# A change to a kernel

A Trainium2 kernel in raw Bass. Each change is traced through the code before it is run; then its result is given, and at the end why.

## The inputs

From the reference program:

~~~python
D_MODEL = 1024
BATCH = 1
SEQ = 256
DEPTH = 2
DEC_BATCH = 8
DEC_SEQ = 1
PAST_LEN = 2048
PAGE_SIZE = 128
N_EVEN = (DEPTH + 1) // 2
N_ODD = DEPTH // 2
SSD_HEAD_DIM = 64
SSD_HEADS = 16
D_SSD = SSD_HEADS * SSD_HEAD_DIM
SSD_GROUPS = 4
SSD_HEADS_PER_GROUP = SSD_HEADS // SSD_GROUPS
SSD_STATE = 128
SSD_CONV = 4
SSD_CHUNK = 128
SSD_CONV_DIM = D_SSD + 2 * SSD_GROUPS * SSD_STATE
DT_MIN = 0.001
DT_MAX = 0.1
GMLP_CHUNK = 128
GMLP_GROUPS = 8
D_GMLP = D_MODEL
GMLP_GROUP_DIM = D_GMLP // GMLP_GROUPS
IN_DIM = D_SSD + SSD_CONV_DIM + SSD_HEADS + 2 * D_GMLP
MIX_DIM = D_SSD + D_GMLP
D_CONF = D_MODEL
CONF_KERNEL = 31
D_FF = 2816
N_EXPERTS = 8
TOP_K = 2
RMS_EPS = 1e-6
LN_EPS = 1e-5
kernel_name = "hybrid_ssd_gmlp_conformer_moe_step"
~~~

The reference program's inputs, by name, type and shape:

~~~text
x_prompt: float32 [1, 256, 1024]
x_sample: float32 [8, 1, 1024]
state_ssm: float32 [1, 8, 16, 64, 128]
state_ssd_conv: float32 [1, 8, 3, 2048]
state_conf_conv: float32 [1, 8, 30, 1024]
norm_mix_even: float32 [1, 1024]
w_in_even: float32 [1, 1024, 5136]
ssd_conv_w: float32 [1, 4, 2048]
ssd_conv_b: float32 [1, 2048]
ssd_dt_bias: float32 [1, 16]
ssd_a_log: float32 [1, 16]
ssd_d: float32 [1, 16]
ssd_norm: float32 [1, 1024]
gmlp_ln_g: float32 [1, 1024]
gmlp_ln_b: float32 [1, 1024]
gmlp_w_s: float32 [1, 8, 128, 128]
gmlp_b_s: float32 [1, 8, 128]
w_out_even: float32 [1, 2048, 1024]
norm_ffn_even: float32 [1, 1024]
ffn_w_gate: float32 [1, 1024, 2816]
ffn_w_up: float32 [1, 1024, 2816]
ffn_w_down: float32 [1, 2816, 1024]
norm_mix_odd: float32 [1, 1024]
conf_w1: float32 [1, 1024, 2048]
conf_b1: float32 [1, 2048]
conf_dw_w: float32 [1, 31, 1024]
conf_dw_b: float32 [1, 1024]
conf_ln_g: float32 [1, 1024]
conf_ln_b: float32 [1, 1024]
conf_w2: float32 [1, 1024, 1024]
conf_b2: float32 [1, 1024]
norm_ffn_odd: float32 [1, 1024]
moe_router: float32 [1, 1024, 8]
moe_w_gate: float32 [1, 8, 1024, 2816]
moe_w_up: float32 [1, 8, 1024, 2816]
moe_w_down: float32 [1, 8, 2816, 1024]
final_norm: float32 [1024]
~~~

## The kernel

This version passes the check below. Parts that the changes do not touch are left out, as marked.

~~~python
from contextlib import ExitStack
import concourse.bass as bass
from concourse import mybir
F32 = mybir.dt.float32
I32 = mybir.dt.int32
ALU = mybir.AluOpType
ACT = mybir.ActivationFunctionType
AX = mybir.AxisListType
P = 128
D = 1024
DC = D // P
TP = 256
TS = 8
T = TP + TS
BLK = 3
# ... lines 16 to 18 left out
HD = 64
# ... lines 20 to 23 left out
EXP = 8
# ... lines 25 to 50 left out
    for r in range(2):
        for b0, b1 in SEGS:
            nb, q0 = b1 - b0, 0
            while q0 < P:
                j, at = divmod(P * b0 + nb * q0, CUT)
                q1 = min(P, q0 + (CUT - at) // nb)
                out.append((3 * r + j, 0, P, r, P * b0, nb, q0, q1, at))
                q0 = q1
    return out
EXITS = {cap: exits(cap) for cap in (64, 96, P)}
def turns(cap):
    if cap == 64:
        return [(UP_BANKS[64][k], k + 1, 0) for k in range(4)]
    if cap == 96:
        return [(6, 1, 0), (7, 3, 0)] + [(k, 4 + k, 0) for k in range(4)]
    return [(0, 2, 0), (1, 4, 0), (2, 6, 0), (6, 8, 0), (7, 10, 0), (3, 12, 0), (0, 6, 1), (1, 12, 2)]
TURNS = {cap: turns(cap) for cap in (64, 96, P)}
TURNS_FIRST = {64: 2, 96: 3, P: 6}
TURNS_OF_DOWN = {64: (1, 2, 3, 4), 96: (3, 4, 5, 6), P: (5, 5, 6, 8)}
def piece_table():
    cols = [2816] * DOWNS + [D * (b1 - b0) for b0, b1 in SEGS for _ in range(2)]
    placed, last, at = [], [], 0
    for n in cols * EXP:
        at = at if at + n <= RING_COLS else 0
        over = [m for m, (a, b) in enumerate(placed) if a < at + n and at < b]
        last.append(max(over + [len(placed) - RING_PIECES, -1]))
        placed.append((at, at + n))
        at += n
    item = range(PIECES * STATIC, PIECES * EXP)
    within = [max((m - item[0] for m in item if m < n and placed[m][0] < placed[n][1] and placed[n][0] < placed[m][1]),
# ... lines 81 to 87 stand in the diff
FPLAIN = 2
PAIRS = FC - FPLAIN
OUT_SUMS = (("s1", 0), "t1", ("s1", 1), ("s1", 2), ("s3", 0), "t3", ("s2", 0), "t2", "t4", ("s4", 0), ("c11", 0),
            ("c11", 1), ("c11", 2), ("s3", 1), ("s2", 1), ("s4", 1), ("s3", 2), ("s2", 2), ("s4", 2), ("s1", 3),
            ("s3", 3), ("s2", 3), ("s4", 3))
OUT_SUM = {name: n + 1 for n, name in enumerate(OUT_SUMS)}
FSUMS = len(OUT_SUMS)
KEPT = 5
FSIDE = 12
FH = FC // 2
TH = T // 2
KC = 31
PE_CHUNKS = (4, 5, 6, 7)
DVE_CHUNKS = (0, 1, 2, 3)
TAPS_BETWEEN = 15
MEANS_AFTER = ((), (0, 4), (1, 5), (6, 7, 2, 3))
TG = 8
CB = 32
REPL = TP + 4 * (TG - 1)
ITEMS = 1 + EXP * XROUNDS
LOADS = FF // 256
RMS_EPS = 1e-6
LN_EPS = 1e-5
NEG_BIG = -1e30
PARAMS = (("norm_mix_even", 8), ("ssd_conv_b", 16), ("ssd_norm", 8), ("gmlp_ln_g", 8), ("gmlp_ln_b", 8),
          ("norm_ffn_even", 8), ("norm_mix_odd", 8), ("conf_b1", 16), ("conf_dw_b", 8), ("conf_ln_g", 8),
          ("conf_ln_b", 8), ("conf_b2", 8), ("norm_ffn_odd", 8))
COL = {}
for _name, _n in PARAMS:
    COL[_name] = sum(n for _, n in PARAMS[:len(COL)])
# ... lines 118 to 229 left out
        item["gather"] = use(4, 5)
        out.append(item)
    return out
USES = bank_uses()
STEP4 = USES[EXP]["start"][0] - USES[EXP - 1]["start"][0]
STEP5 = USES[EXP]["start"][1] - USES[EXP - 1]["start"][1]
EXIT_BASE = [sum(len(EXITS[SEQ_CAP[k]]) for k in range(s)) for s in range(EXP)]
TURN_BASE = [sum(len(TURNS[SEQ_CAP[k]]) for k in range(s)) for s in range(EXP)]
FULL_BASE = [sum(FULLS[SEQ_CAP[k]] for k in range(s)) for s in range(EXP)]
XEXITS, XTURNS, XFULLS = len(EXITS[SEQ_CAP[STATIC]]), len(TURNS[SEQ_CAP[STATIC]]), FULLS[SEQ_CAP[STATIC]]
def build(nc, i, o):
    TILES = psum_tiles()
    NUM = {name: n for n, (name, _) in enumerate(TILES)}
    RING = 7
    ctx = ExitStack()
    with ctx:
        def sb(name, cols, dt=F32, parts=P):
            return ctx.enter_context(nc.sbuf_tensor(name, [parts, cols], dt))
        sems = {}
        def sem(name):
            if name not in sems:
                sems[name] = ctx.enter_context(nc.semaphore(name))
            return sems[name]
        for _, drained in TILES:
            for s, _ in drained:
                sem(s)
        both = sb("both", 32256 + 20800)
        big = both[:, 0:32256]
        ring = big[:, 0:24576]
        sBC = big[0:TS, 25600:26624]
        bstile = big[:, 26624:27648]
# ... lines 261 to 267 stand in the diff
        ident = sb("ident", P)
        ones = sb("ones", P)
        par = sb("par", 512)
        iota = sb("iota", P)
        iota64 = sb("iota64", P)
        rstd = sb("rstd", T)
        muS = sb("muS", T)
        eps = sb("eps", 3)
        row16 = sb("row16", 16, parts=1)
        region = both[:, 32256:32256 + 20800]
        def reg(at, n):
            return region[:, at:at + n]
        rawt = reg(0, XBC * (T + 3))
        raw = rawt.rearrange("p (c t) -> p c t", c=XBC)
        BCr = reg(0, 2048).rearrange("p (s n) -> p s n", s=2)
        t2 = reg(2048, 1024)
        t3 = reg(3072, 1024)
        xct = reg(4272, XBC * T)
        xc = xct.rearrange("p (c t) -> p c t", c=XBC)
        GV = reg(8496, DC * T).rearrange("p (c t) -> p c t", c=DC)
        SQ0 = GV
        dtp = GV[:, 0, :]
        st = reg(10608, 4096).rearrange("p (b c n) -> p b c n", b=4, c=DC)
        xtk = reg(10608, 3072).rearrange("p (k d) -> p k d", k=BLK)
        wsT = reg(14704, 1024)
        cbuf = reg(15728, 384).rearrange("p (c k) -> p c k", c=XBC)
        small = reg(16112, 464)
        dtx, dtm, dta, adt = (small[:, 48 * k:48 * k + 48] for k in range(4))
        ncs = small[:, 192:224]
        tot = small[:, 224:256]
        wend = small[:, 256:288]
# ... lines 299 to 333 left out
        BCS = [BCr[:, :, 0:512], BCr[:, :, 512:1024], scr(0, 1024).rearrange("p (s n) -> p s n", s=2),
               big[:, 24576:25600].rearrange("p (s n) -> p s n", s=2)]
# ... lines 336 to 339 left out
        HT = reg(0, FC * T).rearrange("p (f t) -> p f t", f=FC)
        FSUM = [at.rearrange("p (i c m) -> p i c m", i=4, c=DC // 2) for at in (reg(7920, 2048), Ht[:, 0:2048])]
        FX = reg(16160, 4 * (DC // 2) * TH).rearrange("p (i c t) -> p i c t", i=4, c=DC // 2)
        DSUM = [reg(at, FH * P).rearrange("p (c m) -> p c m", c=FH) for at in (18272, 7920, 12192, 16160)]
        DX = [ring[:, at:at + FH * TH].rearrange("p (c t) -> p c t", c=FH) for at in (4692, 0, 1452, 2904)]
        OX1, OX3, OX2, OX4 = [reg(at, DC * TH).rearrange("p (c t) -> p c t", c=DC) for at in (14704, 1024, 2080, 3136)]
        block8 = lambda at: reg(at, DC * P).rearrange("p (c m) -> p c m", c=DC)
        OS1 = [block8(at) for at in (8496, 9520, 0, 8496)]
        OS2 = OS1[:3] + [block8(9520)]
        OS3 = [block8(at) for at in (4272, 10608, 4272, 10608)]
        OS4 = [block8(at) for at in (11632, 12656, 11632, 12656)]
        KEEP = big[:, 26688:26688 + 7 * TH].rearrange("p (k t) -> p k t", k=7)
        FW = [big[:, 24576 + 1056 * n:24576 + 1056 * (n + 1)].rearrange("p (k t) -> p k t", k=8) for n in range(2)]
        NPE = len(PE_CHUNKS)
        tapw = reg(0, NPE * TG * P).rearrange("p (n g j m) -> p n g j m", n=NPE, g=TG, j=4)
        wperm = reg(20636, 4 * TG * NPE)
        mask32 = sdt[:, 256:256 + CB]
        SQ2 = reg(5808, DC * T).rearrange("p (c t) -> p c t", c=DC)
        Hn = SQ2
        CA0 = 7920
        ca = reg(CA0, DC * (T + 30)).rearrange("p (c t) -> p c t", c=DC)
        ccb = reg(CA0 + 2352, 1920)
        ccbv = ccb.rearrange("p (c b k) -> p c b k", c=DC, b=TS)
        ccr = reg(CA0 + 4272, 2048).rearrange("p (s d) -> p s d", s=2)
        ctmp = reg(CA0 + 6320, 1920)
        CC = reg(CA0 + 8240, DC * T).rearrange("p (c t) -> p c t", c=DC)
        crw = reg(CA0 + 10352, 1024)
        sgb = reg(CA0 + 11376, 2 * T).rearrange("p (s t) -> p s t", s=2)
        siluG = reg(CA0 + 11904, 2 * T).rearrange("p (s t) -> p s t", s=2)
        ctail = reg(CA0 + 12432, 64)
# ... lines 370 to 385 stand in the diff
        SelGT = reg(14912, BLK * P)
        rt = reg(15680, 1408)
        L = rt[:, 0:24]
        rank = rt[:, 24:48]
        m1 = rt[:, 48:72]
        m2 = rt[:, 72:96]
        mask = rt[:, 96:120]
        tmp24 = rt[:, 120:144]
        v12 = rt[:, 144:150]
        gt12 = rt[:, 150:162]
        rtok = rt[:, 162:165]
        cnt = rt[:, 165:173]
        nrf = rt[:, 173:179]
        cmp1 = rt[:, 192:384]
        cmp2 = rt[:, 384:576]
        ltm = reg(20544, 64)
        valid = reg(20608, 3)
        posm = rt[:, 640:664]
        gate = rt[:, 664:688]
        NT = EXP + EXP * XROUNDS + 2
        pos0 = rt[:, 1328:1331]
        ptab = rt[:, 700:700 + 3 * NT].rearrange("p (k n) -> p k n", k=BLK)
        gtab = rt[:, 830:830 + 3 * NT].rearrange("p (k n) -> p k n", k=BLK)
        ssum = rt[:, 960:966]
        shalf = rt[:, 966:969]
        eidx = reg(20612, 8)
        seqr = reg(20620, 8)
        capv = reg(20628, 8)
        key = rt[:, 988:996]
        rank8 = rt[:, 996:1004]
        ordf = rt[:, 1004:1012]
# ... lines 417 to 463 left out
        PIECE_SEMS = [(name, arrived.get(name, 0)) for name in SLOT_SEMS]
        def piece_cols(s, n):
            at = STARTS[PIECES * s + n]
            return both[:, at:at + COLS[n]]
# ... lines 468 to 483 left out
        def _(sp):
# ... lines 485 to 549 left out
                        sem("tables_loaded"), 16)
                    sp.dma_start(o["ssd_conv_sample"][0, :, 0:2, :], i["state_ssd_conv"][0, :, 1:3, :]).then_inc(
                        sem("y_stored"), 16)
                    sp.dma_start(o["conf_conv_sample"][0, :, 0:29, :], i["state_conf_conv"][0, :, 1:30, :]).then_inc(
                        sem("y_stored"), 16)
            sp.wait_ge(sem("conv_prep"), 2 + NPE)
            for n in range(NPE):
                sp.wait_ge(sem(f"copied{n % 2}"), BC_ALL[n % 2] + 16 * (n // 2 + 1))
                for d in range(4):
                    w = REPL - (d == 3)
                    sp.dma_start(rep[n][CB * d:CB * (d + 1), :, 0:w],
                                 spread[n][:, d:d + w].rearrange("(j q) t -> q j t", j=4)).then_inc(
                        sem(REP_SEMS[n][0]), 16)
            def weights_of(e):
                return tuple(i[f"moe_w_{name}"][0, e] for name in ("gate", "up", "down"))
            def load_piece(of, s, n):
                if n < DOWNS:
                    c = n % DC
                    dst = piece_cols(s, n)
                    src = of[n // DC][:, P * c:P * (c + 1), :].rearrange("a p n -> p (a n)")
                else:
                    (b0, b1), r = SEGS[(n - DOWNS) // 2], n % 2
                    dst = piece_cols(s, n).rearrange("p (b n) -> p b n", b=b1 - b0)
                    first = HALF * r + P * b0
                    src = of[2][:, first:first + P * (b1 - b0), :].rearrange("a (p b) n -> p (a b) n", p=P)
                sp.dma_start(dst, src).then_inc(sem(PIECE_SEMS[(PIECES * s + n) % RING_PIECES][0]), 32)
            def first_expert():
                of = weights_of(slice(FIRST_EXPERT, FIRST_EXPERT + 1))
                for n in EARLY:
                    if n in EARLY_WAIT:
# ... lines 580 to 589 stand in the diff
                        sp.wait_ge(sem("w_used"), LAST_OVER[n] + 1)
                    load_piece(of, 0, n)
            def expert(e, s):
                of = weights_of(bass.ds(e, 1))
                for n in range(PIECES):
                    sp.wait_ge(sem("w_used"), LAST_OVER[PIECES * s + n] + 1)
                    load_piece(of, s, n)
            def further_expert(e, seq):
                of = weights_of(bass.ds(e, 1))
                for n in range(PIECES):
                    sp.wait_ge(sem("w_used"), seq * PIECES + (LAST_WITHIN[n] + 1))
                    load_piece(of, STATIC, n)
            first_expert()
            sp.wait_ge(sem("ord_ready"), 1)
            def chosen(s):
                return sp.value_load(tint[0:1, s], min_val=0, max_val=EXP - 1)
            for s in range(1, EXP):
                expert(chosen(slice(s + 2, s + 3)), s)
            sp.wait_ge(sem("ord_ready"), 2)
            rounds = sp.value_load(tint[0:1, 1:2], min_val=1, max_val=XROUNDS + 1)
            with sp.If(rounds > 1):
                with sp.Fori(1, rounds) as r:
                    with sp.Fori(0, EXP) as s:
                        further_expert(chosen(bass.ds(s + 2, 1)), r * EXP + s)
            yp = o["y_prompt"][0].rearrange("(k p) d -> p k d", p=P)
            sp.wait_ge(sem("out_ready"), 1)
            sp.dma_start(yp[:, 0], yout[:, 0, :]).then_inc(sem("y_stored"), 16)
            sp.wait_ge(sem("out_ready"), 2)
            sp.dma_start(yp[:, 1], yout[:, 1, :]).then_inc(sem("y_stored"), 16)
            sp.wait_ge(sem("out_ready"), 3)
            sp.dma_start(o["y_sample"].rearrange("b s d -> (b s) d"), yout[0:TS, 2, :]).then_inc(sem("y_stored"), 16)
        @block.gpsimd
        def _(pool):
            g = nc.gpsimd
            order = [0]
            def then(ins):
                order[0] += 1
                ins.then_inc(sem("pool_step"), 1)
                pool.wait_ge(sem("pool_step"), order[0])
            then(g.memset(ident[:, :], 0.0))
            then(g.memset(wdt[:, DC * 16:DC * 16 + 16], 0.0))
            g.affine_select(out=ident[:, :], in_=ident[:, :], compare_op=ALU.not_equal, fill=1.0, base=0,
                            pattern=[[-1, P]], channel_multiplier=1).then_inc(sem("const_ready"), 1)
            g.memset(ones[:, :], 1.0).then_inc(sem("const_ready"), 1)
            then(g.memset(esel, 0.0))
            g.affine_select(out=esel.rearrange("h c (s m) -> h c s m", s=2),
                            in_=esel.rearrange("h c (s m) -> h c s m", s=2), compare_op=ALU.not_equal, fill=1.0,
                            base=0, pattern=[[-2, DC], [-1, 2], [0, HD]],
                            channel_multiplier=1).then_inc(sem("const_ready"), 1)
# ... lines 639 to 647 stand in the diff
            g.iota(iota[:, :], pattern=[[1, P]], base=0, channel_multiplier=0,
                   allow_small_or_imprecise_dtypes=True).then_inc(sem("const_ready"), 1)
            g.iota(iota64[:, :], pattern=[[0, 2], [1, P // 2]], base=0, channel_multiplier=0,
                   allow_small_or_imprecise_dtypes=True).then_inc(sem("const_ready"), 1)
            pool.wait_ge(sem("ws_loaded"), 16)
            g.affine_select(out=wsn, in_=wsn, compare_op=ALU.is_ge, fill=0.0, base=0,
                            pattern=[[0, DC], [-1, P]], channel_multiplier=1).then_inc(sem("wsn_ready"), 1)
            sdram = i["state_ssm"][0].rearrange("b (c r) p n -> (r p) b c n", r=2)
            odram = o["ssm_sample"][0].rearrange("b (c r) p n -> (r p) b c n", r=2)
            def load_state(b):
                pool.dma_start(st[:, b % 4], sdram[:, b]).then_inc(sem(f"st_loaded{b % 4}"), 16)
            pool.wait_ge(sem("xT_ready"), 6)
            for n in range(3):
                pool.wait_ge(sem(f"w_small{n}"), 16)
            for b in range(4):
                load_state(b)
            pool.wait_ge(sem("dtrep_ready"), 1)
            drv = dtrep.rearrange("p (c k) -> p c k", c=DC)
            def decay(b):
                pool.wait_ge(sem(f"st_loaded{b % 4}"), 16 * (b // 4 + 1))
                s = st[:, b % 4]
                g.tensor_tensor(s, s, bc(drv[:, :, 8 + b], 2, [P, DC, NST]), ALU.mult).then_inc(sem("st_decayed"), 1)
            decay(0)
            decay(1)
            for b in range(TS):
                pool.wait_ge(sem("st_new"), b + 1)
                pool.dma_start(odram[:, b], st[:, b % 4]).then_inc(sem(f"st_stored{b % 4}"), 16)
                if 1 <= b <= 4:
                    pool.wait_ge(sem(f"st_stored{b - 1}"), 16)
                    pool.wait_ge(sem("sy_mul"), b)
                    load_state(b + 3)
                if b + 2 < TS:
                    decay(b + 2)
            pool.wait_ge(sem("ccb_ready"), 4)
            then(g.memset(ltm, 1.0))
# ... lines 683 to 688 stand in the diff
            g.iota(eidx, pattern=[[1, EXP]], base=0, channel_multiplier=0,
                   allow_small_or_imprecise_dtypes=True).then_inc(sem("route_const"), 1)
            g.iota(tokid, pattern=[[P, BLK]], base=0, channel_multiplier=1,
                   allow_small_or_imprecise_dtypes=True).then_inc(sem("route_const"), 1)
            for s in range(EXP):
                g.memset(seqr[:, s:s + 1], float(SEQ_RANK[s])).then_inc(sem("route_const"), 1)
                g.memset(capv[:, s:s + 1], float(SEQ_CAP[s])).then_inc(sem("route_const"), 1)
            g.iota(iota32, pattern=[[0, 4], [1, P // 4]], base=64, channel_multiplier=0,
                   allow_small_or_imprecise_dtypes=True).then_inc(sem("route_const"), 1)
            pool.wait_ge(sem("par_ready"), 2)
            wt = par[:, 256:256 + 240].rearrange("p (k c) -> p c k", c=DC)
            for c in range(DC):
                last = g.tensor_tensor(ctmp[:, 240 * c:240 * (c + 1)].rearrange("p (b k) -> p b k", b=TS), ccbv[:, c],
                                       bc(wt[:, c, :], 1, [P, TS, 30]), ALU.mult)
            last.then_inc(sem("conv_side"), 1)
            pool.wait_ge(sem("h_ready"), 4 * DC)
            pool.wait_ge(sem("conv_prep"), 2)
            wpv = wperm.rearrange("p (j g n) -> p n g j", j=4, g=TG)
            for n in range(NPE):
                g.tensor_tensor(tapw[:, n], bc(mask32, 1, [P, TG * 4, CB]).rearrange("p (g j) m -> p g j m", g=TG),
                                bc(wpv[:, n], 3, [P, TG, 4, CB]), ALU.mult).then_inc(sem("conv_side"), 1)
            pool.wait_ge(sem("res_ready"), 24)
            pool.dma_start(fgain[:, :], i["final_norm"].rearrange("(a n) -> a n", a=1).broadcast_to([P, D])).then_inc(
                sem("fgain_loaded"), 16)
            def fetch_rows(s, t):
                cap = SEQ_CAP[min(s + 1, EXP - 1)]
                pool.wait_ge(sem("rows_known"), t + (s + 1))
                if s:
                    pool.wait_ge(sem("t_full5"), t * STEP5 + (USES[s - 1]["gather"][1] + 1))
                pool.sem_inc(sem("fetch_turn"), 1)
# ... lines 719 to 722 left out
            pool.wait_ge(sem("hrows_stored"), 48)
# ... lines 724 to 736 left out
        def _(act):
# ... lines 738 to 742 left out
            def square(k, c, SQ):
# ... lines 744 to 747 left out
                a.activation(SQ[:, c, :], (accT if k == 3 else XT)[:, c, :], ACT.Square).then_inc(sem("sq_ready"), 1)
# ... lines 749 to 963 left out
            for m, k in enumerate(HTK):
# ... lines 965 to 968 left out
                a.activation(htok[0:n, k // 2, 512 * (k % 2):512 * (k % 2) + 512], tile(("ht", m))[0:n, :], ACT.Copy,
                             scale=rtok[0:n, k // 2:k // 2 + 1]).then_inc(sem("htok_ready"), 1)
            act.wait_ge(sem("htok_ready"), 6)
            for k in range(BLK):
                act.dma_start(hrows[P * k:P * k + ROWS[k], :], htok[0:ROWS[k], k, :]).then_inc(sem("hrows_stored"), 16)
            def moe_xg(cap, n4):
                act.wait_ge(sem("t_full4"), n4 + 1)
                a.activation(xg[:, 0:4, 0:cap], psum[4][:, 0:4 * cap].rearrange("p (c j) -> p c j", c=4),
                             ACT.Copy).then_inc(sem("t_free4"), 1)
            def moe_item(s, t):
                cap = SEQ_CAP[s]
                used = PIECES * s + t * PIECES
                def silu(bank, p0, p1, r, a0, nb, q0, q1, at):
                    if bank == FULLS[cap]:
                        act.wait_ge(sem("w_used"), used + UPS)
                    else:
                        act.wait_ge(sem("gate_full"), t * XFULLS + (FULL_BASE[s] + bank + 1))
                    a.activation(act_view(p0, p1, r, a0, nb, q0, q1), exit_view(GATE_BANKS[cap][bank], p0, p1, nb, q0, q1, at),
                                 ACT.Silu).then_inc(sem("moe_silu"), 1)
                def columns(n):
                    bank = TURNS[cap][n][0]
                    act.wait_ge(sem("t_act"), t * XTURNS + (TURN_BASE[s] + n + 1))
                    if cap == P:
                        k, r = (n % 3, n // 3) if n < 6 else (3, n - 6)
                        b0, b1 = SEGS[k]
                        ins = a.activation(hT128[:, b0:b1, r, :], psum[bank][:, 0:WIDE[k]].rearrange(
                            "p (b j) -> p b j", b=b1 - b0), ACT.Copy)
                    elif cap == 96 and n < 2:
                        w = (384, 320)[n]
                        ins = a.activation(hTt[:, HALF + 384 * n:HALF + 384 * n + w], psum[bank][:, 0:w], ACT.Copy)
                    else:
                        b0, b1 = SEGS[n - 2 if cap == 96 else n]
                        ins = a.activation(hTt[:, P * b0:P * b1], psum[bank][:, 0:P * (b1 - b0)], ACT.Copy)
# ... lines 1002 to 1007 stand in the diff
                for n in range(TURNS_FIRST[cap], len(TURNS[cap])):
                    columns(n)
                act.wait_ge(sem("w_used"), used + PIECES)
                n = 64 if cap == 64 else P
                a.activation(ysb[0:n, 0:512], psum[6][0:n, :], ACT.Copy).then_inc(sem("ysb_lo"), 1)
            moe_xg(SEQ_CAP[0], 0)
            act.wait_ge(sem("gate_diff"), 1)
            a.activation(gt12[:, 0:3], v12[:, 0:3], ACT.Exp).then_inc(sem("gate_exp"), 1)
            for s in range(STATIC):
                moe_item(s, 0)
            act.wait_ge(sem("ord_ready"), 2)
            items = act.value_load(tint[0:1, 0:1], min_val=1, max_val=ITEMS)
            with act.Fori(0, items) as t:
                moe_item(STATIC, t)
            load_root_table()
            for k in range(BLK):
                n = ROWS[k]
                for h in range(2):
                    act.wait_ge(sem("psum_full"), len(TILES) + 2 * k + h + 1)
                    a.activation(fsq[0:n, 512 * h:512 * (h + 1)], psum[LAST_BANK[k][h]][0:n, :], ACT.Square,
                                 accum_out=ssum[0:n, 2 * k + h:2 * k + h + 1]).then_inc(sem("fin_sq"), 1)
                act.wait_ge(sem("fin_sq"), 2 * k + 2)
                act.wait_ge(sem("fin_half"), k + 1)
                a.activation(ssum[0:n, 2 * k:2 * k + 1], ssum[0:n, 2 * k + 1:2 * k + 2], ACT.Sqrt, scale=1.0 / D,
                             bias=shalf[0:n, k:k + 1]).then_inc(sem("fin_root"), 1)
        @block.vector
        def _(dve):
            v = nc.vector
            order = [0]
            def then(ins):
                order[0] += 1
                ins.then_inc(sem("dve_step"), 1)
                dve.wait_ge(sem("dve_step"), order[0])
# ... lines 1041 to 1073 left out
            dve.wait_ge(sem("const_ready"), 1)
            then(v.tensor_reduce(mask32, ident[:, :].rearrange("p (d m) -> p m d", d=4), AX.X, ALU.add))
            dve.wait_ge(sem("const_ready"), 3)
# ... lines 1077 to 1355 left out
            def residual(k, name, bias=None, gain=None):
                for c in range(DC):
# ... lines 1358 to 1367 left out
                    sums = accT if k == 2 else XT
# ... lines 1369 to 1560 left out
                    v.tensor_tensor(sgb[:, 0, :], tile(("cg", 0))[:, 0:T], rstd[:, :], ALU.mult).then_inc(
                        sem("fg_scaled"), 1)
                dve.wait_ge(sem("sg_ready"), c + 1)
                v.scalar_tensor_tensor(out=ca[:, c, 30:30 + T], in0=value, scalar=col("conf_b1", c),
                                       in1=sgb[:, c % 2, :], op0=ALU.add, op1=ALU.mult).then_inc(sem("ca_ready"), 1)
                if c == 0:
                    dve.wait_ge(sem("conv_side"), 1)
                    ctl = ctail.rearrange("p (c b) -> p c b", c=DC)
                    then(v.tensor_reduce(ctail, ctmp.rearrange("p (m k) -> p m k", k=30), AX.X, ALU.add))
                    bd = COL["conf_dw_b"]
                    then(v.tensor_tensor(ctl, ctl, bc(par[:, bd:bd + 8], 2, [P, DC, TS]), ALU.add))
                dve.wait_ge(sem("ca_ready"), c + 1)
                v.scalar_tensor_tensor(out=CC[:, c, TP:T], in0=ca[:, c, 30 + TP:30 + T],
                                       scalar=col("conf_dw_w", 240 + c), in1=ctl[:, c], op0=ALU.mult,
                                       op1=ALU.add).then_inc(sem("cc_samples"), 1)
                if c in DVE_CHUNKS:
                    waiting.append(c)
                if c < DC - 1:
                    taps(TAPS_BETWEEN)
            taps(KC * len(DVE_CHUNKS))
            dve.wait_ge(sem("cc_samples"), DC)
            dve.wait_ge(sem("cc_conv"), len(DVE_CHUNKS))
            dve.wait_ge(sem("cc_taps"), len(PE_CHUNKS))
            layer_norm_mean("lnc_mean", CC, "cc_cent")
            dve.wait_ge(sem("cc_cent"), DC)
            layer_norm_rstd("lnc_var")
            for c in range(DC):
                v.tensor_tensor(CC[:, c, :], CC[:, c, :], rstd[:, :], ALU.mult).then_inc(sem("cc_norm"), 1)
            v.memset(htok[:, 2, :], 0.0).then_inc(sem("moe_zero"), 1)
            after(v.memset(rtok, 0.0))
# ... lines 1591 to 1597 stand in the diff
            v.tensor_copy(L[0:TS, 16:24], tile("lg")[0:TS, 16:24]).then_inc(sem("routed"), 1)
            dve.wait_ge(sem("routed"), 2)
            c1 = cmp1.rearrange("p (k e j) -> p k e j", k=BLK, e=EXP)
            c2 = cmp2.rearrange("p (k e j) -> p k e j", k=BLK, e=EXP)
            Lv = L.rearrange("p (k e) -> p k e", k=BLK)
            lj = bc(Lv, 2, [P, BLK, EXP, EXP])
            le = bc(Lv, 3, [P, BLK, EXP, EXP])
            then(v.tensor_tensor(c2, lj, le, ALU.is_equal))
            after(v.tensor_tensor(c1, lj, le, ALU.is_gt))
            then(v.tensor_tensor(c2, c2, bc(ltm.rearrange("p (e j) -> p e j", e=EXP), 1, [P, BLK, EXP, EXP]), ALU.mult))
            then(v.tensor_tensor(cmp1, cmp1, cmp2, ALU.add))
            then(v.tensor_reduce(rank, cmp1.rearrange("p (m j) -> p m j", j=EXP), AX.X, ALU.add))
            k8 = lambda ap: ap.rearrange("p (k e) -> p k e", k=BLK)
            vb = bc(valid, 2, [P, BLK, EXP])
            v.scalar_tensor_tensor(out=k8(mask), in0=k8(rank), scalar=1.5, in1=vb, op0=ALU.is_lt, op1=ALU.mult).then_inc(
                sem("mask_ready"), 1)
            filled(dve, "rtok")
            v.reciprocal(rtok[:, 0:2], tile("rtok")[:, 0:2]).then_inc(sem("routed"), 1)
            v.reciprocal(rtok[0:TS, 2:3], tile("rtok")[0:TS, 2:3]).then_inc(sem("routed"), 1)
            after(v.scalar_tensor_tensor(out=k8(m1), in0=k8(rank), scalar=0.0, in1=vb, op0=ALU.is_equal, op1=ALU.mult))
            after(v.scalar_tensor_tensor(out=k8(m2), in0=k8(rank), scalar=1.0, in1=vb, op0=ALU.is_equal, op1=ALU.mult))
            filled(dve, "pos")
            dve.wait_ge(sem("mask_ready"), 1)
            k8a = lambda ap: bc(ap, 1, [P, EXP, EXP])
            k8b = lambda ap: bc(ap, 2, [P, EXP, EXP])
            ej = lambda ap: ap.rearrange("p (e j) -> p e j", e=EXP)
            v.scalar_tensor_tensor(out=posm, in0=tile("pos")[:, 0:24], scalar=1000.0, in1=mask, op0=ALU.add,
                                   op1=ALU.mult).then_inc(sem("pos_ready"), 1)
            dve.wait_ge(sem("pos_ready"), 1)
            v.tensor_copy(cnt, tile("pos")[:, 24:32]).then_inc(sem("pos_ready"), 1)
# ... lines 1628 to 1636 left out
            then(v.tensor_tensor(ej(pt1[:, 0:64]), k8a(key), k8b(key), ALU.is_gt))
# ... lines 1638 to 1649 left out
            def moe_xg(cap, n5):
                dve.wait_ge(sem("t_full5"), n5 + 1)
# ... lines 1652 to 1666 left out
            for r in range(XROUNDS):
                after(v.tensor_scalar(nrf[:, 1 + r:2 + r], nrf[:, 0:1], float(SEQ_CAP[EXP - 1] * r), None,
                                      ALU.is_gt))
# ... lines 1670 to 1695 left out
            def gates_turned(n4, n5=None, rows=None):
                dve.wait_ge(sem("t_full4"), n4 + 1)
# ... lines 1698 to 1700 left out
                if n5 is not None:
                    dve.wait_ge(sem("t_full5"), n5 + 1)
                    v.tensor_copy(SelXT[:, :], psum[5][:, 0:BLK * P]).then_inc(sem("t_free5"), 1)
            def scattered(n4, n5):
                for b in range(SCAT):
                    lo, hi = accT[:, b, :], accT[:, SCAT + b, :]
                    dve.wait_ge(sem("t_full4"), n4 + (b + 1))
                    v.tensor_tensor(lo, lo, psum[4][:, 0:T], ALU.add).then_inc(sem("t_free4"), 1)
                    dve.wait_ge(sem("t_full5"), n5 + (b + 1))
                    v.tensor_tensor(hi, hi, psum[5][:, 0:T], ALU.add).then_inc(sem("t_free5"), 1)
            def moe_item(s, t):
# ... lines 1712 to 1725 left out
                else:
                    dve.wait_ge(sem("t_full4"), USES[s]["selT"][0] + 1)
# ... lines 1728 to 1748 left out
                if cap != 64:
                    ins = v.tensor_copy(ysb[:, 512:1024], psum[7][:, :])
                else:
                    ins = v.tensor_copy(ysb[64:128, 0:512], psum[6][64:128, :])
# ... lines 1753 to 1756 left out
            dve.wait_ge(sem("t_full4"), 1)
# ... lines 1758 to 1779 left out
        def _(pe):
# ... lines 1781 to 1830 left out
            pe.wait_ge(sem("const_ready"), 1)
# ... lines 1832 to 1845 left out
            pe.wait_ge(sem("const_ready"), 2)
            for c in range(DC):
                stat("norm0", "sq_ready", 0, SQ0, c)
            pe.wait_ge(sem("const_ready"), 3)
# ... lines 1850 to 1892 left out
                    if s + j != 1 or s:
                        continue
                    pe.wait_ge(sem("xc_ready"), XBC + 1)
                    for k in range(2):
                        ps = claim(("sBC", k))
                        for g in range(GR):
                            ins = tr(ps[0:TS, P * g:P * (g + 1)], xc[:, 8 + 4 * k + g, TP:T], ident[:, :])
                        done(ins)
                    pe.wait_ge(sem("dt_act"), 5)
                    ps = claim("dtT")
                    tr(ps[0:HEADS, 0:8], dta[0:TS, 32:48], ident[0:TS, 0:TS])
                    done(tr(ps[0:HEADS, 8:16], dtx[0:TS, 16:32], ident[0:TS, 0:TS]))
                    pe.wait_ge(sem("dtT_ready"), 1)
                    ps = claim("dtrep")
                    done(mm(ps[:, 0:P], odd, scr(10368, P)[0:HEADS, :], start=True, stop=True))
            for s in range(2):
                w = weights(("in", 3088 + 512 * s)).rearrange("p (c n) -> p c n", c=DC)
                for j in range(4):
                    project(("u", 4 * s + j), w, P * j, DC, H)
                    if s == 0 and j == 1:
                        stat_part("lnv_mean_part", "gv_ready", GV)
                    if s == 0 and j == 2:
                        stat_joined("lnv_mean", SQ1[:, 0, :])
                    if s == 1 and j == 0:
                        stat_part("lnv_var_part", "vsq_ready", SQ1)
                        for k in range(4):
                            q, half = k // 2, k % 2
                            ps = claim(("xtok", k))
                            for i in range(4):
                                ins = tr(ps[:, P * i:P * (i + 1)], xc[:, 4 * half + i, P * q:P * (q + 1)], ident[:, :])
# ... lines 1923 to 1929 stand in the diff
            pe.wait_ge(sem("xc_ready"), XBC + 1)
            for q in range(2):
                ps = claim(("Btok", q))
                for g in range(GR):
                    ins = tr(ps[:, P * g:P * (g + 1)], xc[:, 8 + g, P * q:P * (q + 1)], ident[:, :])
                done(ins)
            for k in range(2):
                ps = claim(("vrow", k))
                for j in range(4):
                    pe.wait_ge(sem("vn_ready"), 4 * k + j + 1)
                    ins = tr(ps[0:TS, P * j:P * (j + 1)], GV[:, 4 * k + j, TP:T], ident[:, :])
                done(ins)
            for k in range(4):
                q, half = k // 2, k % 2
                ps = claim(("vtok", k))
                for j in range(4):
                    ins = tr(ps[:, P * j:P * (j + 1)], GV[:, 4 * half + j, P * q:P * (q + 1)], ident[:, :])
                done(ins)
            pe.wait_ge(sem("xw_ready"), 1)
            pe.wait_ge(sem("btok_ready"), 2)
            for k in range(2):
                ps = claim(("prevT", k))
                for j in range(2):
                    g = 2 * k + j
                    ins = mm(ps[:, 256 * j:256 * (j + 1)], Btok[:, 0, P * g:P * (g + 1)], xw0[:, 256 * g:256 * (g + 1)],
                             start=True, stop=True)
                done(ins)
            pe.wait_ge(sem("wsT_ready"), 2)
            pe.wait_ge(sem("vtok_ready"), 4)
            for g in range(DC):
# ... lines 1960 to 2220 left out
            keep_busy(1, accT[:, 0, :])
# ... lines 2222 to 2225 left out
            for k in range(BLK):
                mm(ps[:, 8 * k:8 * k + 8], supper[:, :], mask[:, 8 * k:8 * k + 8], start=True, stop=k == 0)
# ... lines 2228 to 2233 left out
            keep_busy(3, accT[:, 0, :])
            def gather(cap, value, n4, n5, halves=(0, 1)):
                pe.wait_ge(sem("sel_ready"), value)
                for half in halves:
# ... lines 2238 to 2240 left out
                    for c in range(4):
                        d = 4 * half + c
                        for b in range(BLK):
                            ins = mm(psum[4 + half][:, cap * c:cap * (c + 1)], htok[:, b, P * d:P * (d + 1)],
# ... lines 2245 to 2258 left out
            def turn_gates(value, n4, n5=None, rows=None):
# ... lines 2260 to 2270 left out
                ins.then_inc(sem("t_full4"), 1)
                if n5 is not None:
# ... lines 2273 to 2275 left out
                    ins.then_inc(sem("t_full5"), 1)
            def scatter(cap, value, selT, n4, n5, blocks):
# ... lines 2278 to 2281 left out
                for b in blocks:
                    at = slice(P * b, P * b + P)
                    if cap == 96:
                        pe.wait_ge(sem("t_free4"), n4 + b)
                        pe.wait_ge(sem("t_free5"), n5 + b)
                        for m, turned in enumerate((SelGT, SelXT)):
                            for h in range(2):
                                rows = slice(64 * h, 64 * h + 64)
                                ins = mm(psum[4 + h][:, 0:T], ysb[rows, 512 * m + P * b:512 * m + P * b + P],
# ... lines 2291 to 2294 left out
                    for h, n in enumerate((n4, n5)):
                        pe.wait_ge(sem(f"t_free{4 + h}"), n + b)
                        if cap == P:
                            ins = mm(psum[4 + h][:, 0:T], ysb[:, 512 * h + P * b:512 * h + P * b + P], SelGT[:, 0:T],
                                     start=True, stop=True)
                        else:
                            ins = mm(psum[4 + h][:, 0:T], ysb[64 * h:64 * h + 64, at], SelGT[64 * h:64 * h + 64, 0:T],
                                     start=True, stop=True)
                        ins.then_inc(sem(f"t_full{4 + h}"), 1)
            def sum_rows(k, h):
                n = ROWS[k]
                for j in range(4):
                    mm(psum[LAST_BANK[k][h]][0:n, P * j:P * (j + 1)], accT[:, 4 * h + j, P * k:P * k + n], ident[:, :],
# ... lines 2308 to 2311 left out
            def moe_item(s, t):
                cap = SEQ_CAP[s]
                def piece(n):
                    at = (PIECES * s + n) % RING_PIECES
                    loads = len(range((at - PIECES * s) % RING_PIECES, PIECES, RING_PIECES))
                    name, base = PIECE_SEMS[at]
                    pe.wait_ge(sem(name), t * (32 * loads) + (base + 32 * ((PIECES * s + n) // RING_PIECES + 1)))
# ... lines 2319 to 2474 left out
            for k in range(BLK):
                n = ROWS[k]
                for h in range(2):
                    mm(psum[LAST_BANK[k][h]][0:n, :], SelGT[64 * h:64 * h + 64, P * k:P * k + n],
                       ysb[64 * h:64 * h + 64, 0:512], start=False, stop=True).then_inc(sem("psum_full"), 1)
# ... lines 2480 to 2505 left out
~~~

## The check

Each version is built for the chip and then run in the instruction-level simulator with its race detector on. The run must end, and the outputs must be finite and agree with the reference within bounds. A version can fail by a data race, a semaphore race, a deadlock, NaN or inf, wrong values, a read of memory that it has not written, or a refusal by the build. The simulator fills memory that was never written with NaN and refuses most reads of bytes that still belong to an earlier tile. The race detector takes semaphore waits and drains, with what follows from them, as order. Queue order serves between TensorE's matmuls and transposes, except in the row-tile case below; on another engine it does not order a compute instruction's write after an earlier compute instruction's read, whatever the distance. It also counts as data races, when nothing orders them, two engines on one PSUM bank and 32-partition quadrant, reads included; two matmuls from different row tiles of one tiling mode into one bank and quadrant; and two Pool instructions in which different Q7 cores both read or both write the same 16 partitions, the cores being counted from each operand's start partition. A wait on an engine's compute instruction covers its earlier compute instructions. Most reads of SBUF or PSUM bytes last written under another tensor's name are refused, padding included.

## Change 1, to the kernel above

~~~diff
--- before.py
+++ after.py
@@ -81,7 +81,7 @@
                   default=-1) for n in item]
     return cols, [a for a, _ in placed], last, within
 COLS, STARTS, LAST_OVER, LAST_WITHIN = piece_table()
-EARLY = (0, 2, 1, 3, 8, 4, 5, 6, 7, 9, 10, 11)
+EARLY = (0, 2, 1, 3, 8, 12, 4, 5, 6, 7, 9, 10, 11)
 EARLY_WAIT = {0: ("cg", 7), 1: ("taps", 4), 3: ("taps", 5), 8: ("taps", 7), 4: ("w2", 3), 6: ("w2", 7), 10: ("ht", 5)}
 SLOT_SEMS = ("w_slot0", "mw1", "w_slot1", "w_small0", "w_slot2", "w_small1", "mw6", "w_slot3", "mw8", "w_small2", "mw10",
              "mw11", "mw12")
@@ -261,7 +261,7 @@
         XTt = big[:, 27648:29760]
         Ht = big[:, 29760:31872]
         upper = big[:, 31872:32000]
-        supper = big[:, 32000:32128]
+        supper = both[:, 52160:52288]
         negm = big[:, 32128:32256]
         XT = XTt[:, :].rearrange("p (c t) -> p c t", c=DC)
         H = Ht[:, :].rearrange("p (c t) -> p c t", c=DC)
@@ -370,16 +370,16 @@
         rep = [ring[:, 6144 * n + 4096:6144 * n + 4096 + 4 * REPL] for n in range(4)] + [reg(CA0 + 4272, 4 * REPL)]
         rep = [r.rearrange("p (j t) -> p j t", j=4) for r in rep]
         spread = [nc.dram_tensor(f"spread{n}", [P, REPL + 3], F32).ap() for n in range(NPE)]
-        htok = reg(0, 3072).rearrange("p (k d) -> p k d", k=BLK)
+        htok = reg(7168, 3072).rearrange("p (k d) -> p k d", k=BLK)
         act_sb = reg(4352, 2 * HALF).rearrange("p (r q) -> p r q", r=2)
         fsq = reg(4352, 1024)
         hTt = reg(7168, 2816)
         hT128 = hTt.rearrange("p (b r j) -> p b r j", r=2, j=P)
         hT64 = hTt[:, 0:1408].rearrange("p (b r j) -> p b r j", r=2, j=64)
         hT32 = hTt[:, HALF:HALF + 2 * WIDE[0]].rearrange("p (y b h r j) -> p y b h r j", y=2, h=2, r=2, j=32)
-        accT = reg(9984, DC * T).rearrange("p (c t) -> p c t", c=DC)
+        accT = reg(11008, DC * T).rearrange("p (c t) -> p c t", c=DC)
         yout = both[:, 0:BLK * D].rearrange("p (k d) -> p k d", k=BLK)
-        ysb = reg(12096, 1024)
+        ysb = reg(9984, 1024)
         xg = reg(13120, 1024).rearrange("p (c j) -> p c j", c=DC)
         Sel = reg(14144, BLK * P).rearrange("p (k j) -> p k j", k=BLK)
         SelG = reg(14528, BLK * P).rearrange("p (k j) -> p k j", k=BLK)
@@ -580,10 +580,6 @@
                         filled(sp, EARLY_WAIT[n])
                     if n == 9:
                         sp.wait_ge(sem("res_ready"), 24)
-                    if n == 11:
-                        sp.wait_ge(sem("t_full4"), 1)
-                        sp.wait_ge(sem("t_full5"), 1)
-                        sp.wait_ge(sem("hrows_stored"), 48)
                     load_piece(of, 0, n)
                 for n in range(len(EARLY), PIECES):
                     if LAST_OVER[n] >= 0:
@@ -639,9 +635,6 @@
             then(g.memset(upper[:, :], 1.0))
             g.affine_select(out=upper[:, :], in_=upper[:, :], compare_op=ALU.is_ge, fill=0.0, base=0,
                             pattern=[[1, P]], channel_multiplier=-1).then_inc(sem("const_ready"), 1)
-            then(g.memset(supper[:, :], 1.0))
-            g.affine_select(out=supper[:, :], in_=supper[:, :], compare_op=ALU.is_gt, fill=0.0, base=0,
-                            pattern=[[1, P]], channel_multiplier=-1).then_inc(sem("const_ready"), 1)
             then(g.memset(negm[:, :], 0.0))
             g.affine_select(out=negm[:, :], in_=negm[:, :], compare_op=ALU.is_ge, fill=NEG_BIG, base=0,
                             pattern=[[1, P]], channel_multiplier=-1).then_inc(sem("const_ready"), 1)
@@ -683,6 +676,9 @@
             g.affine_select(out=ltm.rearrange("p (e j) -> p e j", e=EXP), in_=ltm.rearrange("p (e j) -> p e j", e=EXP),
                             compare_op=ALU.is_gt, fill=0.0, base=0, pattern=[[1, EXP], [-1, EXP]],
                             channel_multiplier=0).then_inc(sem("route_const"), 1)
+            then(g.memset(supper[:, :], 1.0))
+            g.affine_select(out=supper[:, :], in_=supper[:, :], compare_op=ALU.is_gt, fill=0.0, base=0,
+                            pattern=[[1, P]], channel_multiplier=-1).then_inc(sem("route_const"), 1)
             then(g.memset(valid, 1.0))
             g.affine_select(out=valid[:, 2:3], in_=valid[:, 2:3], compare_op=ALU.is_gt, fill=0.0, base=TS,
                             pattern=[[0, 1]], channel_multiplier=-1).then_inc(sem("route_const"), 1)
@@ -1002,6 +998,8 @@
                     ins.then_inc(sem("ht_ready"), 1)
                 for part in EXITS[cap]:
                     silu(*part)
+                if s == 0:
+                    act.wait_ge(sem("hrows_stored"), 48)
                 for n in range(TURNS_FIRST[cap]):
                     columns(n)
                 moe_xg(SEQ_CAP[min(s + 1, EXP - 1)], t * STEP4 + USES[s]["gather"][0])
@@ -1591,7 +1589,7 @@
             v.memset(L, 0.0).then_inc(sem("moe_zero"), 1)
             residual(2, "w2", "conf_b2", "norm_ffn_odd")
             reach()
-            dve.wait_ge(sem("route_const"), 5 + 2 * EXP)
+            dve.wait_ge(sem("route_const"), 6 + 2 * EXP)
             dve.wait_ge(sem("moe_zero"), 2)
             filled(dve, "lg")
             v.tensor_copy(L[:, 0:16], tile("lg")[:, 0:16]).then_inc(sem("routed"), 1)
@@ -1923,7 +1921,7 @@
                             done(ins)
                         stat_joined("lnv_var", SQ1[:, 0, :])
             pe.wait_ge(sem("adt_ready"), 1)
-            pe.wait_ge(sem("const_ready"), 8)
+            pe.wait_ge(sem("const_ready"), 7)
             ps = claim("cs")
             mm(ps[:, 0:32], upper[:, :], adt[:, 0:32], start=True, stop=True)
             done(mm(ps[:, 32:64], ones[:, :], adt[:, 0:32], start=True, stop=True))
~~~

### Trace

1. The hunks, in order.
- EARLY gains piece 12 after piece 8, 13 entries in all.
- `supper` moves from big 32000 to both 52160:52288, which is reg 19904:20032.
- `htok` moves from reg 0:3072 to 7168:10240. `accT` moves from 9984:12096 to 11008:13120. `ysb` moves from 12096:13120 to 9984:11008.
- Piece 11 loses its waits on `t_full4`, `t_full5` and `hrows_stored`.
- `supper`'s memset and select leave the `const_ready` sequence and join `route_const` after `ltm`.
- ACT `moe_item` waits for `hrows_stored` 48 when `s == 0`.
- The DVE wait on `route_const` goes from 5 + 2·EXP to 6 + 2·EXP. The PE wait on `const_ready` goes from 8 to 7.

2. Counts. `const_ready` now gets ident 1, ones 2, esel 3, upper 4, negm 5, iota 6, iota64 7, so the PE wait for 7 is met. The printed waits for 1, 2 and 3 concern ident, ones and esel, whose places are unchanged. `route_const` gets ltm 1, supper 2, valid 3, eidx 4, tokid 5, then 16 from the loop and iota32, giving 22 = 6 + 16. `then` keeps its own count, so `pool_step` stays consistent. Both totals agree.

3. Ring geometry. Pieces 0 to 12 are 2816 columns each. Piece 10 is 28160:30976. Piece 11 is 30976:33792, that is H's tail, `upper`, old `supper`, `negm` and reg 0:1536. Piece 12 is 33792:36608, reg 1536:4352, ending where `act_sb` starts. Thirteen pieces make 36608 columns, and piece 13 wraps to 0 with LAST_OVER 0. `range(len(EARLY), PIECES)` starts at 13, so piece 12 is loaded once, on slot semaphore `mw12`. No load is doubled or lost.

4. Does piece 12 land on live bytes? It is issued after `filled(sp, ("taps", 7))`. `tapw` is reg 0:4096 (4·8·128), and PE_CHUNKS are 4 to 7. Chunk 7 is the last tap tile if the PE follows that tuple; its tap loop is left out. A wait on a PE instruction covers earlier ones, so `tapw` is dead then. HT (0:5808) belongs to the earlier FFN. The old `htok` at 0:3072 would have collided with this load, and it has moved. `Hn` begins at 5808, clear of it.

5. Does piece 11 still need the removed waits? They protected `htok` at 0:1536 from the first gather and the row store, plus `supper`. Both have left the piece. H's tail 30976:31872 remains: piece 10, issued just before on the same queue, already waits for ("ht", 5) and overwrites H's start. That wait also precedes piece 11's issue, so the six transposes are finished. `upper` and `negm` are printed only in the SSD part. The position matmul reads `supper`, now elsewhere. Its companion lines 2228 to 2233 are left out.

6. `supper` at reg 19904:20032. `siluG` is 19824:20352, so the two share bytes. `sgb` ends at 19824 and `ctail` starts at 20352, so neither touches it. Could Pool write it while `siluG` is live? Pool first waits for `ccb_ready` 4. `ccb` derives from `ccr` at 12192:14240, which overlaps `DSUM[2]` at 12192:13600, so the two are not live together. The actual `siluG` accesses and the load of `ccr` are left out, so that `siluG` is dead by `ccb_ready` 4 is likely, not shown. Later overlap: `ltm` starts at 20544 and `rt` ends at 17088. The destinations of `fgain` and the fetched rows are left out. PE reads `supper` with `mask`, which DVE produces after waiting for `route_const` 22. The first read follows the write.

7. `htok` at 7168:10240. DVE clears `htok[:, 2, :]`, reg 9216:10240, inside `ca` (7920:10272). Readers of `ca`: DVE taps are covered by `cc_conv` ≥ 4, and the sample columns by `cc_samples` ≥ 8. The DMA copies to `spread` feed `rep`, which feeds the PE taps, and DVE waits for `cc_taps` ≥ 4. `layer_norm_mean` and the variance then wait for still later PE tiles. Any transposes of `ca` for the state output are in left-out PE lines; if issued before the statistics, the wait on those covers them. Printed lines show no unordered reader.

8. ACT writes blocks 0 and 1 of `htok` later. `SQ2` (5808:7920) overlaps 7168:7920. `scale=rtok[...]` needs the token norm, which comes from PE work on the squares, so a square buffer there would be consumed by then. Block 2's cleared part begins at 9216, beyond `SQ2`.

9. `accT` at 11008:13120 overlaps `ccb` (10272:12192) and `ccr` (12192:14240). Pool's product reads `ccb`, and DVE waits for `conv_side` 1 before finishing the samples. Pool itself waited for `ccb_ready` 4, which follows the transposes of `ccr`. `rep[4]` at 12192 is not indexed in the printed `range(NPE)` loop. `accT` ends at 13120, exactly where `xg` begins.

10. `hTt` (7168:9984) and `ysb` (9984:11008) now overlay `htok`. For s = 0, ACT waits for all three row stores, 3·16 = 48, before any `columns`; the full DMA count means the reads are done. The gather of item 0 on PE precedes the transposes that raise `t_act`, so it too is finished. ACT's `ysb[:, 0:512]` (9984:10496) comes later still. DVE's `ysb[:, 512:1024]` is 10496:11008, outside `htok`. DVE's cap-64 `ysb` branch would hit 9984:10240 only on partitions 64:128, while the block 2 store reads 8 rows; the gather reads are behind PE progress. The silu outputs go to `act_sb` 4352:7168, ending at `htok`'s first byte.

11. Can the new ACT wait hang? The stores are issued earlier by ACT itself and depend on nothing in the item. SP's loads only lose waits. No cycle appears.

12. Weighing: the bytes and counts that are printed close. The riskiest new access is the `htok` block 2 memset over `ca`, closed by `dve.wait_ge(sem("cc_taps"), len(PE_CHUNKS))` and the norm waits after it. Next is `supper` over `siluG`, resting on `ccb_ready`. If something fails, an unseen accessor of one of these places would be a data race. The forecast is a pass.

Verdict before the run: it passes the check (chance of passing: 77 in 100).

### Result

The version passed the check. It also gave the right result on a Trainium2 chip.

## Why change 1 passed

A near version failed with a data race:

~~~text
RaceCondition: Single-core race (core 0)
WRITE(both) without proper synchronization with prior op READ(both) which is PE instruction #2196, but this WRITE is only synchronized with PE instructions through #2192. The current op is SDMA packets on HWDGE queue of SP (qSPDynamicHW) engines 0,1,2,3,4,5,6,7,8,9,10,11,12,13,14,15 (#106 on engine 0).
Prior Instruction I-7288 :  PE Matmult out=[dt.float32@ps5_set+16:[[512, 128], [1, 8]]] in=[dt.float32@both_set+48048:[[53056, 128], [1, 8]], dt.float32@both_set+32000:[[53056, 128], [1, 128]]] start_tensor_calc=True stop_tensor_calc=False tile_size=(128, 128) tile_position=(0, 0) 
[cut]
~~~

From that version to this one (the hunks that bear on the fault; one other is left out):

~~~diff
--- before.py
+++ after.py
@@ -262,5 +262,5 @@
         Ht = big[:, 29760:31872]
         upper = big[:, 31872:32000]
-        supper = big[:, 32000:32128]
+        supper = both[:, 52160:52288]
         negm = big[:, 32128:32256]
         XT = XTt[:, :].rearrange("p (c t) -> p c t", c=DC)
@@ -636,7 +636,4 @@
             g.affine_select(out=upper[:, :], in_=upper[:, :], compare_op=ALU.is_ge, fill=0.0, base=0,
                             pattern=[[1, P]], channel_multiplier=-1).then_inc(sem("const_ready"), 1)
-            then(g.memset(supper[:, :], 1.0))
-            g.affine_select(out=supper[:, :], in_=supper[:, :], compare_op=ALU.is_gt, fill=0.0, base=0,
-                            pattern=[[1, P]], channel_multiplier=-1).then_inc(sem("const_ready"), 1)
             then(g.memset(negm[:, :], 0.0))
             g.affine_select(out=negm[:, :], in_=negm[:, :], compare_op=ALU.is_ge, fill=NEG_BIG, base=0,
@@ -680,4 +677,7 @@
                             compare_op=ALU.is_gt, fill=0.0, base=0, pattern=[[1, EXP], [-1, EXP]],
                             channel_multiplier=0).then_inc(sem("route_const"), 1)
+            then(g.memset(supper[:, :], 1.0))
+            g.affine_select(out=supper[:, :], in_=supper[:, :], compare_op=ALU.is_gt, fill=0.0, base=0,
+                            pattern=[[1, P]], channel_multiplier=-1).then_inc(sem("route_const"), 1)
             then(g.memset(valid, 1.0))
             g.affine_select(out=valid[:, 2:3], in_=valid[:, 2:3], compare_op=ALU.is_gt, fill=0.0, base=TS,
@@ -1588,5 +1590,5 @@
             residual(2, "w2", "conf_b2", "norm_ffn_odd")
             reach()
-            dve.wait_ge(sem("route_const"), 5 + 2 * EXP)
+            dve.wait_ge(sem("route_const"), 6 + 2 * EXP)
             dve.wait_ge(sem("moe_zero"), 2)
             filled(dve, "lg")
@@ -1920,5 +1922,5 @@
                         stat_joined("lnv_var", SQ1[:, 0, :])
             pe.wait_ge(sem("adt_ready"), 1)
-            pe.wait_ge(sem("const_ready"), 8)
+            pe.wait_ge(sem("const_ready"), 7)
             ps = claim("cs")
             mm(ps[:, 0:32], upper[:, :], adt[:, 0:32], start=True, stop=True)
~~~

The place most likely to break is `supper` under the early load of piece 11. At 2816 columns per piece, piece 11 covers both 30976:33792, so it contains the old `supper`, 32000:32128. The change also removes piece 11's waits on `t_full4`, `t_full5` and `hrows_stored`. What still stands before it on SP is piece 10's wait for `("ht", 5)`.

The near version kept `big[:, 32000:32128]`. Its message names a PE read of `both_set+32000` and `both_set+48048`. The second is 32256 + 15680 + 96 + 16, that is `mask[:, 16:24]`, so the read is the position matmul at k = 2. The write is an SP DMA ordered only through PE #2192, while the read is #2196. That the DMA is piece 11 is likely, since the message gives no destination.

`supper = both[:, 52160:52288]` takes the table out of the piece. Pool now writes it after its `ccb_ready` wait, counted in `route_const`. DVE waits for 6 + 16 = 22 before making `mask`, which the matmul also reads. The `const_ready` total drops to 7 to match.

The deciding rule is the check's: a write and a read of the same bytes that nothing orders are a race. The passing kernel before the change had the same address, protected by the removed waits: the `t_full4` and `t_full5` waits follow later PE work.

The trace in hindsight. The forecast was right. Step 5 decided it: it saw that the removed waits had protected `supper` and that the table had left piece 11. Step 2's counts of 7 and 22 and step 6's address 19904:20032 agree with the code. 

Step 12 ranked the `htok` memset over `ca` above `supper`; the near run shows a concrete race on the old `supper` bytes. Steps 4, 6, 7, 8 and 10 leaned partly on left-out lines: the tap loop, the `siluG` accesses, other readers of `ca`, the token norm, and the gather order with `ROWS`. Step 3's wrap of piece 13 also uses an unprinted `RING_COLS`. The pass settles these doubts for the checked run; the chip result shows right values there.

To carry over. When a load loses its waits so that it can start earlier, list every buffer inside its destination columns, small constant tables included. For each, find either a new address or a remaining wait that covers its last read, and recount the semaphore totals if its initialisation moves.
